# A change to a kernel

A Trainium2 kernel in raw Bass. Each change is traced through the code before it is run; then its result is given, and at the end why.

## The inputs

From the reference program:

~~~python
D_MODEL = 1024
BATCH = 1
SEQ = 128
DEPTH = 2
DEC_BATCH = 1
DEC_SEQ = 512
PAST_LEN = 128
GRID_W = 64
N_EVEN = (DEPTH + 1) // 2
N_ODD = DEPTH // 2
CHUNK = 128
Q_BLOCK = 128
EPS = 1e-6
RET_HEADS = 8
RET_DK = 64
RET_DV = 128
RET_Q = RET_HEADS * RET_DK
RET_V = RET_HEADS * RET_DV
SSM_D_INNER = 1024
SSM_HEADDIM = 64
SSM_HEADS = SSM_D_INNER // SSM_HEADDIM
SSM_GROUPS = 4
SSM_RATIO = SSM_HEADS // SSM_GROUPS
SSM_STATE = 128
SSM_XBC = SSM_D_INNER + 2 * SSM_GROUPS * SSM_STATE
HYB_IN = 2 * RET_Q + 2 * RET_V + SSM_D_INNER + SSM_XBC + SSM_HEADS
HYB_MIX = RET_V + SSM_D_INNER
ATT_HEADS = 16
ATT_KV_HEADS = 4
ATT_RATIO = ATT_HEADS // ATT_KV_HEADS
ATT_HD = 64
ATT_QKV = (ATT_HEADS + 2 * ATT_KV_HEADS) * ATT_HD
ROT_FREQS = ATT_HD // 4
ROPE_BASE = 10000.0
FFN_HIDDEN = 2816
kernel_name = 'hybrid_retention_ssd_gqa_prefix_dit_step'
~~~

The reference program's inputs, by name, type and shape:

~~~text
x_prompt: float32 [1, 128, 1024]
x_sample: float32 [1, 512, 1024]
state_ret: float32 [1, 1, 2, 8, 64, 128]
state_ssm: float32 [1, 1, 2, 16, 128, 64]
cache_attn_k: float32 [1, 1, 128, 4, 64]
cache_attn_v: float32 [1, 1, 128, 4, 64]
c: float32 [1, 1024]
c_ctx: float32 [1024]
w_mod: float32 [2, 1024, 6144]
b_mod: float32 [2, 6144]
norm_mix: float32 [2, 1024]
norm_ffn: float32 [2, 1024]
ffn_w_up: float32 [2, 1024, 5632]
ffn_conv_w: float32 [2, 3, 5632]
ffn_conv_b: float32 [2, 5632]
ffn_w_down: float32 [2, 2816, 1024]
hyb_w_in: float32 [1, 1024, 6160]
hyb_w_out: float32 [1, 2048, 1024]
ret_log_decay: float32 [1, 2, 8]
ret_gn_gain: float32 [1, 1024]
ssm_conv_w: float32 [1, 3, 2048]
ssm_conv_b: float32 [1, 2048]
ssm_a_log: float32 [1, 2, 16]
ssm_dt_bias: float32 [1, 2, 16]
ssm_d: float32 [1, 2, 16]
ssm_norm_gain: float32 [1, 1024]
attn_w_qkv: float32 [1, 1024, 1536]
attn_q_gain: float32 [1, 64]
attn_k_gain: float32 [1, 64]
attn_w_o: float32 [1, 1024, 1024]
~~~

## The kernel

This version passes the check below. Parts that the changes do not touch are left out, as marked.

~~~python
import concourse.bass as bass
from concourse import mybir
from contextlib import ExitStack
D_MODEL, SEQ, DEC, PAST = 1024, 128, 512, 128
KT = D_MODEL // 128
FFN = 2816
FT = FFN // 128
PARTS = [8, 7, 7]
FIRST = [0, 8, 15]
NCH = 5
TOK = 644
HALF = TOK // 2
# ... lines 13 to 17 left out
AH, AG, AR, AD = 16, 4, 4, 64
EPS = 1e-6
UNIT = 1024
RAW = 4
C_ID, C_TRIF, C_TRIB, C_NEGF, C_NEGB, C_IJF, C_IJB, C_ONES, C_ID2 = [128 * n for n in range(9)]
C_COMB = C_ID2 + 64
C_SIGN = C_COMB + 2
C_RPOS = C_SIGN + 1
C_EPS = C_RPOS + 4
C_ID32 = C_EPS + 1
C_ALL = C_ID32 + 32
# ... lines 29 to 59 left out
    both = np.stack([cos, sin], 0).reshape(2, 4, 128, 64)
    return np.ascontiguousarray(both.transpose(2, 0, 1, 3)).astype(np.float32)
def build(nc, a, o):
# ... lines 63 to 65 left out
    ADD, SUB, MUL, MAX, MIN = ALU.add, ALU.subtract, ALU.mult, ALU.max, ALU.min
    class Stage:
        pass
    stages, order = {}, []
    def stage(name, K, M, src, fm=True):
        s = Stage()
        s.name, s.K, s.M, s.src, s.fm = name, K, M, src, fm
        s.u0 = sum(t.M for t in order)
        s.f0 = sum(t.M for t in order if t.fm)
        stages[name] = s
# ... lines 76 to 88 left out
        for n, (first, K) in enumerate(zip(FIRST, PARTS)):
# ... lines 90 to 94 left out
    stage("wo", KT, 8, a["attn_o"])
    ffn_stages(1)
# ... lines 97 to 108 stand in the diff
        def S(name):
            if name not in sems:
                sems[name] = ctx.enter_context(nc.semaphore(name))
            return sems[name]
        def sb(name, shape, dt=F32):
            return ctx.enter_context(nc.sbuf_tensor(name, shape, dt))
        cst = sb("cst", [128, C_ALL])
        ident = cst[:, C_ID:C_ID + 128]
        tri = [cst[:, C_TRIF:C_TRIF + 128], cst[:, C_TRIB:C_TRIB + 128]]
        ones = cst[:, C_ONES:C_ONES + 128]
        eps = cst[:, C_EPS:C_EPS + 1]
        x = sb("x", [128, KT, TOK])
        raw = sb("raw", [128, RAW, UNIT])
# ... lines 122 to 124 left out
        cond_r = sb("cond_r", [128, KT, 128])
# ... lines 126 to 138 left out
        ssq, rs = sb("ssq", [128, TOK]), sb("rs", [128, 2, NCH])
        hf2 = sb("hf2", [128, 2, TOK])
# ... lines 141 to 143 left out
        sq, tn = u_sb, t_sb
# ... lines 145 to 151 left out
        A0 = nc.sbuf_base
# ... lines 153 to 166 left out
        A = Region(A0, A_BYTES)
# ... lines 168 to 170 left out
        bTM = A("bTM", [128, NCH, 512])
        daTM = A("daTM", [128, NCH, 128])
        cum_r = A("cum_r", [128, NCH, 128], F32R)
# ... lines 174 to 185 left out
        Tx = hf2[:, :, 0:640].rearrange("p b (c t) -> p b c t", c=NCH)
        inter = nc.alloc_sbuf_tensor_at("inter", [128, 2, 4, 128], F32, offset=cond_at)
        sout = nc.alloc_sbuf_tensor_at("sout", [128, 2, 2, 4, 64], F32, offset=modrow_at)
# ... lines 189 to 194 stand in the diff
        qkT = A("qkT", [128, 8, TOK])
        kTM, vTM = A("kTM", [128, NCH, 512]), A("vTM", [128, NCH, 1024])
        gT = A("gT", [128, KT, TOK])
# ... lines 198 to 214 left out
        A = Region(A0, A_BYTES)
# ... lines 216 to 237 left out
        A = Region(A0, A_BYTES)
        hid_hi, hid_lo = A("hid_hi", [128, 8, TOK], F32R), A("hid_lo", [128, 8, TOK], F32R)
        ps = ctx.enter_context(nc.psum_tensor("ps", [128, 8, 512], F32))
        def pj(f):
            return ps[:, 2 * (f % 2):2 * (f % 2) + 2, 0:HALF]
        flat = ps[:, :, :].rearrange("p b c -> p (b c)")
        TP = flat[:, 2048:2048 + 640].rearrange("p (c t) -> p c t", c=NCH)
        B6, B7 = flat[:, 3072:3584], flat[:, 3584:4096]
# ... lines 246 to 267 left out
        MA = stages["modA"].M
        def sp_unit(sp, s, r, j):
# ... lines 270 to 277 stand in the diff
            if b >= UNITS:
                return
# ... lines 280 to 286 stand in the diff
                return
            n, i = KOF[b] * 128, b
            dve.wait_ge(S("w_hi"), i + 1 - MA + 4 * j)
            dve.tensor_tensor(w_lo[:, i % 2, 0:n], raw[:, b % RAW, 0:n], w_hi[:, i % 2, 0:n].bitcast(F32),
                              SUB).then_inc(S("w_lo"), 1)
# ... lines 292 to 299 left out
        def pe_unit(pe, s, r, j, X, used=None):
            b, f = s.u0 + r, s.f0 + r
            pe.wait_ge(S("w_lo"), b + 1 - MA + 2 * j)
            if f >= 2 or not isinstance(j, int):
                pe.wait_ge(S(f"pj_read{f % 2}"), f // 2 + j)
            for k in range(s.K):
                last = pe_tile(pe, s, r, k, b, f, X)
                if used and k < s.K - 1:
                    last.then_inc(S(used), 1)
# ... lines 309 to 321 stand in the diff
                    pe_begin(pe, s, r)
                low = None
# ... lines 324 to 330 left out
                if k == s.K - 1:
                    last.then_inc(S("pe_unit"), 1)
        def evac_wait(eng, s, r, j, step=4):
            eng.wait_ge(S("pe_unit"), s.u0 + r + 1 + step * j)
        def tp_read(s, r):
# ... lines 336 to 340 left out
        def tp_free(pe, t):
            pe.wait_ge(S("tp_read"), t)
        def tp_full(eng, t):
            eng.wait_ge(S("tp_full"), t + 1)
        H, HID = (h_hi, h_lo), (hid_hi, hid_lo)
# ... lines 346 to 361 stand in the diff
            slot = q % 2
            pe.wait_ge(S("mod_rows"), q + 1)
            for c in range(4):
                at = COLS0 + 8 * q + 2 * c
                last = pe.matmul(B7[:, at:at + 2], modrow[:, slot, c * 128:(c + 1) * 128],
                                 cst[:, C_COMB:C_COMB + 2], start=True, stop=True)
            last.then_inc(S("mod_cols"), 1)
        def pe_modA(pe):
# ... lines 370 to 381 stand in the diff
            if q >= 2:
# ... lines 383 to 394 stand in the diff
            act_split(act, MA)
        ALL_MODS = modT[:, :, :, :].rearrange("p l m g -> p (l m) g")
        ALL_BIAS = bmod[:, :, :].rearrange("p l m -> p (l m)")
        QA = 8
# ... lines 399 to 404 left out
        def sp_half(sp, i):
            for k in range(2):
                h = 2 * i + k
                if h >= 2:
                    sp.wait_ge(S("mod_mac"), 2 * (h - 1))
                sp.dma_start(mrawA[:, k, :], a["w_modB"][i:i + 1, :, k * 512:(k + 1) * 512].rearrange("a p n -> (a p) n")
                             ).then_inc(S(f"ld_half{k}"), 16)
        def sp_mod(sp, m):
            if m >= 4 * QA + 2:
                sp.wait_ge(S("mod_mac"), 4 * (m - 1))
            sp.dma_start(mrawB[:, m % 2, :], a["w_modB"][m:m + 1].rearrange("a p n -> (a p) n")).then_inc(S(f"ld_mod{m % 2}"), 16)
        def dve_mod_unit(dve, i):
            q, r = i // 4, i % 4
            for k in range(2):
                if i < 4 * QA:
                    w = mrawA[:, k, :]
                    dve.wait_ge(S(f"ld_half{k}"), 16 * (i + 1))
                else:
                    w = mrawB[:, i % 2, k * 512:(k + 1) * 512]
                    dve.wait_ge(S(f"ld_mod{i % 2}"), 16 * ((i - 4 * QA) // 2 + 1))
                for g in range(2):
                    n = 4 * i + 2 * k + g
                    c, acc = csil[:, 2 * r + k, g:g + 1], macc(q)[:, g, :]
                    if r == 0 and k == 0:
                        ins = dve.tensor_scalar(acc, w, c, None, MUL)
                    else:
                        dve.wait_ge(S("mod_mac"), n - 1)
                        ins = dve.scalar_tensor_tensor(acc, w, c, acc, MUL, ADD)
                    ins.then_inc(S("mod_mac"), 1)
            if r == 3:
                flip = flipA if q < QA else flipB
                if q:
                    dve.wait_ge(S("mod_part"), q)
                for g in range(2):
                    dve.wait_ge(S("mod_mac"), 4 * i + 3 + g)
                    dve.transpose(flip[:, 512 * g:512 * g + 512], macc(q)[:, g, :]).then_inc(S("mod_flip"), 1)
                dve.wait_ge(S("mod_flip"), 2 * q + 2)
                dve.tensor_reduce(part[:, q, :, :], flip[:, :].rearrange("p (g b c) -> p g b c", g=2, c=32), AX.X, ADD
                                  ).then_inc(S("mod_part"), 1)
# ... lines 444 to 450 left out
        def dve_mod(dve, name, cols):
# ... lines 452 to 459 left out
            else:
                src = B7[:, COLS0 + 2 * t0:COLS0 + 2 * t1].rearrange("p (m g) -> p m g", g=2)
                dve.tensor_tensor(ALL_MODS[:, t0:t1, :], src,
                                  ALL_BIAS[:, t0:t1].unsqueeze(2).to_broadcast([128, t1 - t0, 2]), ADD).then_inc(S("mod"), 1)
# ... lines 464 to 473 left out
        NORMS = ["norm00", "normS", "norm01", "norm10", "norm11"]
        APPLIED = ["norm00", "normS", "retT", "norm01", "norm10", "norm11"]
# ... lines 476 to 485 stand in the diff
            if name in WIDE and k == KT - 1:
                act.wait_ge(S("sq_add"), SQ0[name] + k - 1)
                if ready_a:
                    act.wait_ge(*ready_a)
                act.activation(sq[:, 1, half(0)], src_k[:, half(0)], ACT.Square).then_inc(S("sq_a"), 1)
                if ready:
                    act.wait_ge(*ready)
                act.activation(sq[:, 1, half(1)], src_k[:, half(1)], ACT.Square).then_inc(S("sq"), 1)
# ... lines 494 to 498 left out
            act.activation(sq[:, k % 2, :], src_k, ACT.Square).then_inc(S("sq"), 1)
        def dve_add_square(dve, name, k):
            n = SQ0[name] + k
            dve.wait_ge(S("sq"), KT * NORMS.index(name) + k + 1)
            if n:
                dve.wait_ge(S("sq_add"), n)
            if k == 0:
                dve.tensor_copy(ssq[:, :], sq[:, 0, :]).then_inc(S("sq_add"), 1)
            else:
                dve.tensor_tensor(ssq[:, :], ssq[:, :], sq[:, k % 2, :], ADD).then_inc(S("sq_add"), 1)
        MS = flat[:, 2048 + 640:2048 + 640 + NCH]
        def pe_ms(pe, name, use):
            pe.wait_ge(S("sq_add"), SQ0[name] + KT)
            tp_free(pe, use)
            for c in range(NCH):
                last = pe.matmul(MS[:, c:c + 1], ssq[:, chunk(c)], ones[:, 0:1], start=True, stop=True)
            last.then_inc(S("ms"), 1)
        def pe_wide(pe, name):
# ... lines 517 to 542 stand in the diff
        def act_warm(act):
# ... lines 544 to 553 stand in the diff
        GROUPS = ((PROMPT, 0), (SAMPLE, 128))
        def dve_apply(dve, name, src, scale, shift, hook=None):
            n0, wide = KT * APPLIED.index(name), name in WIDE
            def scaled(k):
                d = k
                if k == 0 and n0:
                    dve.wait_ge(S("h_hi"), n0)
# ... lines 561 to 567 stand in the diff
                dve.wait_ge(S("h_hi"), n0 + k + 1)
                for (c0, c1), at in GROUPS:
                    hi = h_hi[:, k, c0:c1].bitcast(F32)
                    if shift is None:
                        ins = dve.tensor_tensor(h_lo[:, k, c0:c1], tn[:, k % 2, c0:c1], hi, SUB)
# ... lines 573 to 597 stand in the diff
                    hi = h_hi[:, k, c0:c1]
                    if shift is None:
                        ins = act.activation(hi, tn[:, k % 2, c0:c1], ACT.Copy)
# ... lines 601 to 607 left out
        def act_conv_in(act, s, r, j, cw):
# ... lines 609 to 611 left out
            act.activation(two(u_sb[:, r % 2, :]), pj(s.f0 + r), ACT.Copy).then_inc(S("cv_u"), 1)
            act.activation(two(t_sb[:, r % 2, :]), pj(s.f0 + r), ACT.Identity, bias=cw[:, r + 4 * j, 3:4] if isinstance(j, int) else cw[:, ds(r + 4 * j, 1), 3],
                           scale=cw[:, r + 4 * j, 1:2] if isinstance(j, int) else cw[:, ds(r + 4 * j, 1), 1]).then_inc(tp_read(s, r), 1)
# ... lines 615 to 632 left out
        def pe_T(pe, name, i, src, ready):
            pe.wait_ge(*ready)
            tp_free(pe, tp_base[name] + i)
            for c in range(NCH):
                last = pe.transpose(TP[:, c, :], src[:, chunk(c)], ident)
            last.then_inc(S("tp_full"), 1)
        def dve_T(dve, name, i, dst):
            tp_full(dve, tpf_base[name] + i)
            dve.tensor_copy(dst, TP).then_inc(S("tp_read"), 1)
        PIECES = [(0, 0, 0, 128, 0), (1, 0, 130, HALF, 130), (1, 1, 0, 320, HALF)]
        def dve_residual(dve, s, r, gate, first=False):
# ... lines 644 to 650 left out
            ins.then_inc(tp_read(s, r), 1)
        def act_out_stage(act, s, norm=None):
            for r in range(s.M):
# ... lines 654 to 656 left out
                if norm:
                    f = s.f0 + r
                    act_square(act, norm, r, x[:, r, :], (tp_read(s, r), f // 2 + 1), (S("res_a"), WIDE.index(norm) if r == s.M - 1 else 0))
# ... lines 660 to 671 stand in the diff
                if not norm or r < s.M - 1:
                    dve_split(dve, s.u0 + r + 2)
                else:
                    dve_add_square(dve, norm, r - 1)
                dve_residual(dve, s, r, gate, norm and r == s.M - 1)
                if units is not None:
                    dve_mod_unit(dve, units + r)
                dve_late(dve, s, r)
                if r in hooks:
                    hooks[r]()
                if norm and 0 < r < s.M - 1:
                    dve_add_square(dve, norm, r - 1)
# ... lines 684 to 764 left out
        def dve_dt(dve):
# ... lines 766 to 768 left out
            def step(ins):
                n[0] += 1
                ins.then_inc(S("da"), 1)
                dve.wait_ge(S("da"), n[0])
            dve.wait_ge(tp_read(s, 0), s.f0 // 2 + 1)
# ... lines 774 to 778 left out
            step(dve.scalar_tensor_tensor(sT[:, 1, :], sT[:, 1, :], -1.0, da2[:, :], ADD, SUB))
            step(dve.tensor_tensor(da1[:, :], da1[:, :], sT[:, 0, :], ADD))
            step(dve.tensor_tensor(da1[:, :], da1[:, :], sT[:, 1, :], SUB))
# ... lines 782 to 788 stand in the diff
            return ("Y0", 0) if p == 0 else ("Y", p - 1)
        def tp_at(use):
            return tp_base[use[0]] + use[1]
# ... lines 792 to 795 left out
        def pe_bT(pe, r):
            pe_T(pe, BT[r][0], BT[r][1], bcT[:, r, :], (S("silu"), 9 + r))
        def pe_G(pe, g):
# ... lines 799 to 802 left out
            last.then_inc(S("tp_full"), 1)
        def pe_cum(pe):
            pe.wait_ge(S("tp_read"), tp_base["da"] + 1)
            for c in range(NCH):
# ... lines 807 to 861 stand in the diff
                        dst = sT[:, r % 2, :]
                    else:
# ... lines 864 to 872 stand in the diff
            dve.tensor_scalar(ncum[:, :, :, :], CUM, -1.0, None, MUL)
# ... lines 874 to 883 stand in the diff
                for r in range(8):
# ... lines 885 to 899 stand in the diff
        LOADS = ((0, 0), (0, 1), None, (1, 0), (1, 1))
        def load_bank(n):
            return flat[:, 512 * (n % 2):512 * (n % 2) + 512].rearrange("p (c t) -> p c t", c=4)
        def pe_decay(pe, p, i):
# ... lines 904 to 907 left out
            def pick(r, d):
                row = 32 * d + 2 * p + r
# ... lines 910 to 921 left out
        def act_decay(act, p, i):
# ... lines 923 to 926 left out
            for b in range(4):
                (r, d), c = (LOADS[i], b) if LOADS[i] else ((b // 2, b % 2), 4)
                ins = act.activation(E[2 * (p % 2) + r][:, d, c, :], load_bank(n)[:, b, :], ACT.Exp,
                                     bias=ncum[:, c, d, 2 * p + r:2 * p + r + 1])
# ... lines 931 to 952 left out
        def pe_out(pe, p, chunks):
# ... lines 954 to 966 left out
            if chunks[-1] == NCH - 1:
                last.then_inc(S("tp_full"), 1)
        def pe_ssd(pe):
# ... lines 970 to 976 stand in the diff
                if p < PAIRS:
# ... lines 978 to 992 left out
        def act_ssd(act):
            act.wait_ge(S("cum_d"), 2)
            act_G(act, 1)
            for p in range(PAIRS + 1):
                if p < PAIRS:
                    g, at = p // 2, 2 * (p % 2)
# ... lines 999 to 1018 left out
        def dve_ssd(dve):
            dve.wait_ge(S("ld_s0"), 16)
            for p in range(PAIRS):
# ... lines 1022 to 1045 left out
                for d in range(2):
                    dve.tensor_tensor(inter[:, d, :, :].rearrange("p c (h v) -> p c h v", h=2),
                                      ITP[:, :, d, :].rearrange("p c (h v) -> p c h v", h=2),
                                      ecum[:, 1:5, d, hs].unsqueeze(3).to_broadcast([128, 4, 2, 64]), MUL).then_inc(S("ssd_sc"), 1)
                dve.wait_ge(S("ssd_v"), 5 * p + 5)
                for d in range(2):
                    dve.wait_ge(S("ssd_sc"), 2 * p + d + 1)
                    if d:
                        dve.wait_ge(S("ssd_t"), 2 * p + 1)
# ... lines 1055 to 1061 stand in the diff
                xh = xs_chunks(p).rearrange("p c (h v) -> p c h v", h=2)
                def scaled(out, by):
                    pool.tensor_tensor(out.rearrange("p c (h v) -> p c h v", h=2), xh, by, MUL).then_inc(S("ssd_v"), 1)
# ... lines 1065 to 1070 left out
                for d in range(2):
                    at = 32 * d + 2 * p
# ... lines 1073 to 1154 left out
        def act_last_g(act):
# ... lines 1156 to 1158 left out
            act.activation(two(gT[:, 7, :]), pj(s.f0 + 7), ACT.Silu).then_inc(tp_read(s, 7), 1)
        def dve_ret_in(dve):
            for n, name in enumerate(("qk", "v", "g")):
                s = stages[name]
                for r in range(7 if name == "g" else 8):
# ... lines 1164 to 1167 left out
                    elif 4 <= i < 12:
                        dve_T(dve, "v", i - 4, vTM[:, :, (i - 4) * 128:(i - 3) * 128])
                    if name == "qk" and r == 2:
                        dve_rstd(dve, "normS")
# ... lines 1172 to 1178 stand in the diff
                for h in range(RH):
                    last = act.activation(m[:, h, :], cst[:, at:at + 128], ACT.Exp, scale=lrow[:, d * 8 + h:d * 8 + h + 1])
# ... lines 1181 to 1183 left out
            act.activation(rtot[:, :, :], lpair[:, :, :], ACT.Exp, scale=128.0).then_inc(S("ret_set"), 1)
# ... lines 1185 to 1191 left out
        def pe_ret(pe):
            all_read(pe, stages["wo_ssm"].f0 + 8)
            pe.wait_ge(S("tp_read"), tp_base["normS"] + 1)
            for p in range(4):
# ... lines 1196 to 1199 left out
                for e in range(2):
                    rows = slice(64 * e, 64 * e + 64)
# ... lines 1202 to 1213 left out
                for e in range(2):
                    rows = slice(64 * e, 64 * e + 64)
# ... lines 1216 to 1229 left out
        def act_ret(act):
# ... lines 1231 to 1233 left out
            with act.Fori(0, 4) as p:
                for d in range(2):
                    for e in range(2):
                        act.activation(kw[:, d, :, 64 * e:64 * e + 64], kTM[:, :, ds(p * 128 + 64 * e, 64)], ACT.Copy,
                                       scale=rdec[:, 2 + d, ds(2 * p + e + 8 * d, 1)]).then_inc(S("ret_kw"), 1)
# ... lines 1239 to 1363 left out
        def act_flip(act, n):
# ... lines 1365 to 1370 left out
            else:
                for e in range(2):
                    for half in range(2):
                        to = K2h[64 * half:64 * half + 64, 2 * n + e, :, :]
# ... lines 1375 to 1460 left out
                    dve.tensor_copy(vtok[:, :, (i - 2) * 128:(i - 1) * 128], TP).then_inc(S("tp_read"), 1)
# ... lines 1462 to 1473 left out
        PART_OF = ((0, 2), (2, 3), (3, 4), (4, 5))
# ... lines 1475 to 1483 left out
        def pe_att(pe):
            t0 = tp_base["att"]
            def scores(n):
                g, c, r = place(n)
                b0, b1 = blocks(c)
# ... lines 1489 to 1507 left out
            def values(u, part):
                g, c, _ = place(AR * u)
                b0, b1 = blocks(c)
                p0, p1 = PART_OF[part]
# ... lines 1512 to 1585 left out
        def dve_att(dve):
# ... lines 1587 to 1590 left out
            def share(u):
                dve.wait_ge(S("at_e"), AR * u + AR)
                at = AR * (u % 2)
# ... lines 1594 to 1600 left out
                dve.tensor_copy(PT[:, u % 2, 0:nb, r, :], TP[:, 0:nb, :]).then_inc(S("tp_read"), 1)
# ... lines 1602 to 1633 left out
        def pool_att(pool):
            for u in range(N_ATT // AR):
                at = AR * (u % 2)
# ... lines 1637 to 1639 left out
                pool.tensor_tensor(dg[:, u % 2, :, :], ident.unsqueeze(1).to_broadcast([128, AR, 128]),
                                   prs[:, at:at + AR].unsqueeze(2).to_broadcast([128, AR, 128]), MUL).then_inc(S("at_d"), 1)
        def gate(l, part):
            return lambda k, g: modcol(l, part, k, g)
        def gain(l, w):
            return lambda k, g: gains[:, l, w, k, g:g + 1]
        N_SMALL = 9
        block = ctx.enter_context(nc.Block())
# ... lines 1648 to 1665 stand in the diff
            for s in order[1:]:
                if s.name == "xs":
                    for r in range(8):
                        sp_unit(sp, s, r, 0)
                        if r == 1:
                            for t, src in small:
                                sp.dma_start(t, src).then_inc(S("ld_small"), 16)
                    continue
                if s.name == "bc":
                    sp.dma_start(s0[:, :, :, :], a["s_ssm"]).then_inc(S("ld_s0"), 16)
                if s.name in ("z", "qk", "v", "g", "wo_ssm", "wo_ret") or s.name[:3] in ("up0", "dn0"):
                    for r in range(s.M):
                        sp_unit(sp, s, r, 0)
                        b = s.u0 + r - stages["qk"].u0
                        if b - 3 == i and i < 4 * QA:
                            if i == 0:
                                sp.wait_ge(S("ssd_t"), SH)
                            sp_half(sp, i)
                            i += 1
                        late = s.u0 + r - 4
# ... lines 1686 to 1698 stand in the diff
                    sp.dma_start(kpast[:, :, :], a["k_past"]).then_inc(S("ld_kpast"), 16)
                    sp.wait_ge(S("hid_ready"), FT)
                    sp.dma_start(vpast[:, :], a["v_past"]).then_inc(S("ld_vpast"), 16)
# ... lines 1702 to 1756 left out
        def _(dve):
# ... lines 1758 to 1770 left out
            dve_ret_in(dve)
# ... lines 1772 to 1778 stand in the diff
            dve_out_stage(dve, stages["wo_ret"], gate(0, 2), "norm01", None, {4: lambda: dve_mod(dve, "modC", MA // 4 + 2)})
            dve_rstd(dve, "norm01")
            dve_apply(dve, "norm01", x, gain(0, 1), gate(0, 3), lambda: dve_split(dve, stages["wo_ret"].u0 + 9))
# ... lines 1782 to 1803 left out
        def _(pe):
# ... lines 1805 to 1809 left out
            pe_stage(pe, stages["wo_ssm"], H, hready("normS"), {2: lambda: pe_mod_sum(pe, 0, 2)})
            pe_ret(pe)
# ... lines 1812 to 1829 stand in the diff
                pe_stage(pe, stages[f"dn1{n}"], HID, ("hid_ready", s.p0))
# ... lines 1831 to 1843 left out
def kernel(x_prompt, x_sample, state_ret, state_ssm, cache_attn_k, cache_attn_v, c, c_ctx,
# ... lines 1845 to 1851 left out
    A = {}
# ... lines 1853 to 1865 left out
    for at in range(0, 128, 32):
# ... lines 1867 to 1879 left out
    for at in range(0, 128, 64):
# ... lines 1881 to 1899 left out
    ins, arrays = {}, {}
# ... lines 1901 to 1903 left out
        ins[name] = nc.dram_tensor(f"in_{name}", v.shape, f, kind="ExternalInput").ap()
# ... lines 1905 to 1914 left out
~~~

## The check

Each version is built for the chip and then run in the instruction-level simulator with its race detector on. The run must end, and the outputs must be finite and agree with the reference within bounds. A version can fail by a data race, a semaphore race, a deadlock, NaN or inf, wrong values, a read of memory that it has not written, or a refusal by the build. The simulator fills memory that was never written with NaN and refuses most reads of bytes that still belong to an earlier tile.

## Change 1, to the kernel above

~~~diff
--- before.py
+++ after.py
@@ -97,12 +97,12 @@
     KOF = [s.K for s in order for _ in range(s.M)]
     UNITS = len(KOF)
     tp_base, tpf_base, n, full = {}, {}, 0, 0
-    for name, uses in (("norm00", 1), ("xs", 8), ("da", 1), ("b0", 1), ("cumT", 1), ("b", 3), ("G01", 2), ("G2", 1),
+    for name, uses in (("norm00", 1), ("da", 1), ("xs", 8), ("b", 4), ("G01", 2), ("G2", 1),
                        ("Y0", 1), ("G3", 1), ("Y", 7), ("k", 4), ("v", 8), ("normS", 1), ("retT", 8), ("norm01", 1),
                        ("norm10", 1), ("qkv", 12), ("att", AG * NCH * AR), ("norm11", 1)):
         tp_base[name], tpf_base[name] = n, full
         n += uses
-        full += 0 if name in ("norm00", "norm01", "norm10", "norm11") else uses
+        full += uses
     ctx = ExitStack()
     with ctx:
         sems = {}
@@ -189,6 +189,7 @@
         W = Region(early, A0 + A_BYTES - early)
         daT, da1, da2 = W("daT", [128, TOK]), hf2[:, 0, :], hf2[:, 1, :]
         sT = W("sT", [128, 2, TOK])
+        modw = nc.alloc_sbuf_tensor_at("modw", [128, 16 - RAW, UNIT], F32, offset=A0)
         mrawA = nc.alloc_sbuf_tensor_at("mrawA", [128, 2, 512], F32, offset=cond_at)
         maccA = nc.alloc_sbuf_tensor_at("maccA", [128, 2, 512], F32, offset=modrow_at)
         A = Region(mark, A0 + A_BYTES - mark)
@@ -270,8 +271,8 @@
             b = s.u0 + r
             if b >= MA + RAW or not isinstance(j, int) or j:
                 sp.wait_ge(S("w_lo"), b - RAW + 1 - MA + 4 * j)
-            elif b >= RAW:
-                sp.wait_ge(S("pe_unit"), b - RAW + 1)
+            else:
+                sp.wait_ge(S("pe_unit"), b - MA + 1)
             sp.dma_start(raw[:, b % RAW, 0:s.K * 128],
                          s.src[ds(r + 4 * j, 1)].rearrange("a p n -> (a p) n")).then_inc(S(f"w_in{b % RAW}"), 16)
         def act_split(act, b, j=0):
@@ -280,7 +281,7 @@
             n, i = KOF[b] * 128, b
             if i >= MA + 2:
                 act.wait_ge(S("pe_unit"), b - 1 + 4 * j)
-            act.wait_ge(S(f"w_in{b % RAW}"), 16 * (b // RAW + 1) + 16 * j)
+            act.wait_ge(S(f"w_in{b % RAW}"), 16 * ((b - MA) // RAW + 2) + 16 * j)
             act.activation(w_hi[:, i % 2, 0:n], raw[:, b % RAW, 0:n], ACT.Copy).then_inc(S("w_hi"), 1)
         def dve_split(dve, b, j=0):
             if b >= UNITS:
@@ -309,13 +310,15 @@
             last.then_inc(S("pe_unit"), 1)
         SKEW = ((0, 0), (1, 0), (0, 1), (1, 1), (0, 2), (0, 3), (1, 2), (0, 4), (0, 5), (1, 3), (0, 6), (0, 7),
                 (1, 4), (1, 5), (1, 6), (1, 7))
+        LATER = ((0, 0), (0, 1), (0, 2), (0, 3), (1, 0), (1, 1), (1, 2), (0, 4), (0, 5), (1, 3), (1, 4), (0, 6), (0, 7),
+                 (1, 5), (1, 6), (1, 7))
         def pe_begin(pe, s, r):
             b, f = s.u0 + r, s.f0 + r
             pe.wait_ge(S("w_lo"), b + 1 - MA)
             if f >= 2:
                 pe.wait_ge(S(f"pj_read{f % 2}"), f // 2)
         def pe_first(pe, units, X, ready):
-            steps = SKEW if len(units) == 2 else [(0, k) for k in range(units[0][0].K)]
+            steps = (LATER if units[0][0].name == "wo_ssm" else SKEW) if len(units) == 2 else [(0, k) for k in range(units[0][0].K)]
             for n, k in steps:
                 s, r = units[n]
                 if k == 0:
@@ -346,16 +349,19 @@
         def rows_at(q):
             return flat[:, 1024 + 512 * (q % 2):1536 + 512 * (q % 2)]
         COLS0 = 320
+        def sp_modA(sp, m):
+            to, done = (raw[:, m, :], S(f"w_in{m}")) if m < RAW else (modw[:, m - RAW, :], S(f"ld_modA{m}"))
+            sp.dma_start(to, a["w_modA"][m:m + 1].rearrange("a p n -> (a p) n")).then_inc(done, 16)
         def pe_mod_unit(pe, m):
             q, r = m // 4, m % 4
-            b = stages["modA"].u0 + m
-            pe.wait_ge(S(f"w_in{b % RAW}"), 16 * (b // RAW + 1))
+            w = raw[:, m, :] if m < RAW else modw[:, m - RAW, :]
+            pe.wait_ge(S(f"w_in{m}") if m < RAW else S(f"ld_modA{m}"), 16)
             if r == 0 and q >= 2:
                 pe.wait_ge(S("mod_rows"), q - 1)
             for k in range(2):
                 kk = 2 * r + k
                 row = 32 * (kk % 4)
-                last = pe.matmul(rows_at(q)[row:row + 32, :], cond_r[:, kk, 0:32], raw[:, b % RAW, k * 512:(k + 1) * 512],
+                last = pe.matmul(rows_at(q)[row:row + 32, :], cond_r[:, kk, 0:32], w[:, k * 512:(k + 1) * 512],
                                  start=(kk < 4), stop=(kk >= 4))
             last.then_inc(S("pe_unit"), 1)
         def pe_mod_cols(pe, q):
@@ -370,12 +376,14 @@
             pe.wait_ge(S("cond"), 2)
             for m in range(MA):
                 pe_mod_unit(pe, m)
-                if m == 5:
+                if m == 6:
                     pe.wait_ge(S("ld_cst"), 16)
-                if m % 4 == 1 and m > 4:
+                if m % 4 == 2 and m > 4:
                     pe_mod_cols(pe, m // 4 - 1)
-                if m == 10:
+                if m == 11:
                     pe_wide(pe, "norm00")
+                if m == 13:
+                    pe_spread(pe, "norm00")
             pe_mod_cols(pe, MA // 4 - 1)
         def act_rows(act, q):
             act.wait_ge(S("pe_unit"), 4 * q + 4)
@@ -383,12 +391,14 @@
                 act.wait_ge(S("mod_cols"), q - 1)
             act.activation(modrow[:, q % 2, :], rows_at(q), ACT.Copy).then_inc(S("mod_rows"), 1)
         def act_modA(act):
-            act.wait_ge(S("ld_x"), 16)
             for k in range(KT):
+                act.wait_ge(S(f"ld_x{k}"), 16)
                 act_square(act, "norm00", k, x[:, k, :])
-                if k in (1, 5):
+                if k in (1, 6):
                     act_rows(act, k // 4)
-            act.wait_ge(S("ld_cst"), 16)
+                if k == 6:
+                    act.wait_ge(S("ld_cst"), 16)
+                    act_warm(act)
             act_root(act, "norm00")
             act_rows(act, 2)
             act_rows(act, 3)
@@ -476,10 +486,11 @@
         WIDE = [p for p in NORMS if p != "normS"]
         STEP0, SQ0, TN0 = {}, {}, {}
         for p in NORMS:
-            STEP0[p] = sum(2 if q in WIDE else 1 for q in NORMS[:NORMS.index(p)])
+            STEP0[p] = NORMS.index(p)
             SQ0[p] = sum(KT - 1 if q in WIDE else KT for q in NORMS[:NORMS.index(p)])
             TN0[p] = sum(KT for q in NORMS[:NORMS.index(p)])
-        rbc = hf2[:, 0, :]
+        QC = TOK // 4
+        MSQ, rq = B6[:, 0:QC], hf2[:, 0, 0:QC]
         def half(hh):
             return slice(hh * HALF, (hh + 1) * HALF)
         def act_square(act, name, k, src_k, ready=None, ready_a=None):
@@ -517,26 +528,31 @@
             i = NORMS.index(name)
             tp_free(pe, tp_base[name])
             pe.wait_ge(S("sq_add"), SQ0[name] + KT - 1)
-            for hh in range(2):
-                pe.matmul(ps[:, 4 + hh, 0:HALF], ones, ssq[:, half(hh)], start=True, stop=False)
-            for hh in range(2):
-                if hh == 0:
+            for q in range(4):
+                pe.matmul(MSQ[32 * q:32 * q + 32, :], ones[:, 0:32], ssq[:, QC * q:QC * q + QC], start=True, stop=False)
+            for q in range(4):
+                if q == 0:
                     pe.wait_ge(S("sq_a"), WIDE.index(name) + 1)
-                else:
+                elif q == 2:
                     pe.wait_ge(S("sq"), KT * (i + 1))
-                pe.matmul(ps[:, 4 + hh, 0:HALF], ones, sq[:, 1, half(hh)], start=False, stop=True).then_inc(S("ms"), 1)
+                last = pe.matmul(MSQ[32 * q:32 * q + 32, :], ones[:, 0:32], sq[:, 1, QC * q:QC * q + QC], start=False, stop=True)
+            last.then_inc(S("ms"), 1)
         def pe_spread(pe, name):
             pe.wait_ge(S("rstd"), STEP0[name] + 1)
             tp_free(pe, tp_base[name])
+            if name in WIDE:
+                for q, c0, c1 in ((0, 0, QC), (1, QC, 2 * QC), (2, 2 * QC, 3 * QC), (3, 3 * QC, 512), (3, 512, TOK)):
+                    last = pe.matmul(flat[:, 2048 + c0:2048 + c1], ident[:, 32 * q:32 * q + 1].to_broadcast([128, 128]),
+                                     rq[:, c0 - QC * q:c1 - QC * q], start=True, stop=True)
+                last.then_inc(S("tp_full"), 1)
+                return
             for c in range(NCH):
                 last = pe.matmul(TP[:, c, :], rs[:, 1, c:c + 1].to_broadcast([128, 128]), ident, start=True, stop=True)
             last.then_inc(S("tp_full"), 1)
         def act_root(act, name):
             if name in WIDE:
-                for hh in range(2):
-                    act.wait_ge(S("ms"), STEP0[name] + hh + 1)
-                    act.activation(rbc[:, half(hh)], ps[:, 4 + hh, 0:HALF], ACT.Sqrt, bias=eps,
-                                   scale=1.0 / D_MODEL).then_inc(S("root"), 1)
+                act.wait_ge(S("ms"), STEP0[name] + 1)
+                act.activation(rq, MSQ, ACT.Sqrt, bias=eps, scale=1.0 / D_MODEL).then_inc(S("root"), 1)
                 return
             act.wait_ge(S("ms"), STEP0[name] + 1)
             act.activation(rs[:, 0, :], MS, ACT.Sqrt, bias=eps, scale=1.0 / D_MODEL).then_inc(S("root"), 1)
@@ -544,10 +560,8 @@
             act.activation(warm[:, :], eps, ACT.Sqrt)
         def dve_rstd(dve, name):
             if name in WIDE:
-                for hh in range(2):
-                    dve.wait_ge(S("root"), STEP0[name] + hh + 1)
-                    dve.reciprocal(rbc[:, half(hh)], rbc[:, half(hh)]).then_inc(S("rstd"), 1)
-                dve.wait_ge(S("rstd"), STEP0[name] + 2)
+                dve.wait_ge(S("root"), STEP0[name] + 1)
+                dve.reciprocal(rq, rq).then_inc(S("rstd"), 1)
                 return
             dve.wait_ge(S("root"), STEP0[name] + 1)
             dve.reciprocal(rs[:, 1, :], rs[:, 0, :]).then_inc(S("rstd"), 1)
@@ -561,7 +575,8 @@
                 if d >= 2:
                     dve.wait_ge(S("h_ready"), n0 + k - 2 + 1)
                 for (c0, c1), at in GROUPS:
-                    by = rbc[:, c0:c1] if wide else flat[:, 2048 + at:2048 + at + c1 - c0]
+                    p0 = 2048 + (c0 if wide else at)
+                    by = flat[:, p0:p0 + c1 - c0]
                     ins = dve.scalar_tensor_tensor(tn[:, d % 2, c0:c1], src[:, k, c0:c1], scale(k, int(at > 0)), by, MUL, MUL)
                 ins.then_inc(S("tn"), 1)
             def low(k):
@@ -573,25 +588,23 @@
                     else:
                         ins = dve.scalar_tensor_tensor(h_lo[:, k, c0:c1], tn[:, k % 2, c0:c1], shift(k, int(at > 0)), hi, ADD, SUB)
                 ins.then_inc(S("h_ready"), 1)
-            if not wide:
-                tp_full(dve, tpf_base[name])
+            tp_full(dve, tpf_base[name])
             for k in range(KT + 1):
                 if k < KT:
                     scaled(k)
-                if k == KT and hook and not wide:
-                    hook()
                 if k:
                     low(k - 1)
+                if k == 4 and hook and not wide:
+                    hook()
                 if k == 1 and hook and wide:
                     hook()
             dve.memset(ssq[:, 0:1], 0.0).then_inc(S("tp_read"), 1)
         def act_apply(act, name, scale=None, shift=None, hook=None, used=None):
             wide = name in WIDE
             for k in range(KT):
-                if used and k == KT - 1:
+                if used and k == 4:
                     hook()
-                    hook = None
-                elif used:
+                elif used and k < 4:
                     act.wait_ge(S(used), k + 1)
                 act.wait_ge(S("tn"), TN0[name] + k + 1)
                 for g, ((c0, c1), at) in enumerate(GROUPS):
@@ -660,12 +673,12 @@
                     if r == s.M - 2:
                         act_warm(act)
         LATE = [("wo_ret", r) for r in range(7)]
-        for n, k in enumerate((8, 8, 4)):
+        for n, k in enumerate((8, 8, 5)):
             LATE += [(f"up0{n}", r) for r in range(1, 2 * PARTS[n], 2)] + [(f"dn0{n}", r) for r in range(k)]
-        assert len(LATE) == 81 - 4 * QA
+        assert len(LATE) == 82 - 4 * QA
         def dve_late(dve, s, r):
             if (s.name, r) in LATE:
-                dve_mod_unit(dve, 4 * QA - 1 + LATE.index((s.name, r)))
+                dve_mod_unit(dve, 4 * QA - 2 + LATE.index((s.name, r)))
         def dve_out_stage(dve, s, gate, norm=None, units=None, hooks={}):
             all_read(dve, s.f0)
             for r in range(s.M):
@@ -782,7 +795,9 @@
             dve.wait_ge(S("set"), 6)
             step(dve.tensor_scalar(daT[:, :], da1[:, :], dtp[:, 2:3], None, MUL))
             assert n[0] == 7
-        BT = [("b0", 0), ("b", 0), ("b", 1), ("b", 2)]
+        BT = [("b", r) for r in range(4)]
+        CUMT = ((slice(0, 4), B7[0:64, 0:512].rearrange("p (c t) -> p c t", c=4)),
+                (slice(4, 5), B6[0:64, 320:448].rearrange("p (c t) -> p c t", c=1)))
         GU = [("G01", 0), ("G01", 1), ("G2", 0), ("G3", 0)]
         CUM, TOT = B6[:, 0:160].rearrange("p (c d h) -> p c d h", c=NCH, d=2), B6[:, 160:320].rearrange("p (c d h) -> p c d h", c=NCH, d=2)
         def yuse(p):
@@ -807,55 +822,58 @@
                 for d in range(2):
                     pe.matmul(CUM[:, c, d, :], tri[d], daTM[:, c, 64 + 32 * d:64 + 32 * d + SH], start=True, stop=True)
             pe.matmul(TOT, ones, daTM[:, :, 64:128].rearrange("p c (d h) -> p c d h", d=2)[:, :, :, 0:SH],
-                      start=True, stop=True).then_inc(S("cum"), 1)
-            tp_free(pe, tp_base["cumT"])
+                      start=True, stop=True)
             for c in range(NCH):
                 for d in range(2):
-                    last = pe.matmul(TP[32 * d:32 * d + 32, c, :], daTM[:, c, 64 + 32 * d:96 + 32 * d], tri[d],
+                    last = pe.matmul(CUMT[c // 4][1][32 * d:32 * d + 32, c % 4, :], daTM[:, c, 64 + 32 * d:96 + 32 * d], tri[d],
                                      start=True, stop=True)
-            last.then_inc(S("tp_full"), 1)
+            last.then_inc(S("cumT"), 1)
         def pe_ssd_in(pe):
             xs_, bc = stages["xs"], stages["bc"]
             pe_first(pe, ((stages["dt"], 0), (xs_, 0)), H, hready("norm00"))
             for r in range(1, 8):
                 pe_unit(pe, xs_, r, 0, H)
-                if r >= 2:
+                if r == 1:
+                    pe_T(pe, "da", 0, daT[:, :], (S("da"), 7))
+                else:
                     pe_T(pe, "xs", r - 2, sT[:, r % 2, :], (S("silu"), r - 1))
+                if r == 3:
+                    pe_cum(pe)
             for r in range(8):
                 pe_unit(pe, bc, r, 0, H)
                 if r < 2:
                     pe_T(pe, "xs", 6 + r, sT[:, r, :], (S("silu"), 7 + r))
-                elif r == 2:
-                    pe_T(pe, "da", 0, daT[:, :], (S("da"), 7))
-                    pe_bT(pe, 0)
-                elif r == 3:
-                    pe_cum(pe)
-                elif r < 7:
-                    pe_bT(pe, r - 3)
-                if r >= 6:
+                elif r < 6:
+                    pe_bT(pe, r - 2)
+                else:
                     pe_G(pe, r - 6)
         def act_G(act, g):
             tp_full(act, tpf_at(GU[g]))
             act.activation(bcT[:, g, 0:640].rearrange("p (c t) -> p c t", c=NCH), TP, ACT.Copy).then_inc(S("tp_read"), 1)
         def act_cum(act):
-            act.wait_ge(S("cum"), 1)
+            act.wait_ge(S("cumT"), 1)
             act.activation(ecum[:, :, :, :], CUM, ACT.Exp)
             act.activation(etot[:, :, 0, :], TOT[:, 1:4, 0, :], ACT.Exp)
             for k in range(3):
                 ins = act.activation(etot[:, k, 1, :], TOT[:, 4 - k, 1, :], ACT.Exp)
             ins.then_inc(S("cum_e"), 1)
+            for cs, part_ in CUMT:
+                ins = act.activation(cum_r[0:64, cs, :], part_, ACT.Copy)
+            ins.then_inc(S("cum_e"), 1)
+        def act_wdt(act):
             act.wait_ge(S("cum_d"), 1)
             act.activation(wdt[:, :, :, :], wdt[:, :, :, :], ACT.Exp).then_inc(S("cum_e"), 1)
-            tp_full(act, tpf_base["cumT"])
-            act.activation(cum_r[0:64, :, :], TP[0:64, :, :], ACT.Copy).then_inc(S("cum_e"), 1)
         def act_ssd_in(act):
             for name in ("xs", "bc"):
                 s = stages[name]
                 for r in range(8):
                     c = s.c0 + r
                     evac_wait(act, s, r, 0)
-                    act_split(act, s.u0 + r + 2)
+                    if name == "xs" or r < 7:
+                        act_split(act, s.u0 + r + 2)
                     act_conv_in(act, s, r, 0, sconv[:, c - r:c - r + 8, :])
+                    if name == "bc" and r == 7:
+                        act_split(act, s.u0 + r + 2)
                     if name == "xs":
                         if r >= 2:
                             act.wait_ge(S("tp_full"), tpf_base["xs"] + r - 1)
@@ -864,9 +882,11 @@
                         dst = bcT[:, r, :]
                     act.wait_ge(S("cv_done"), c + 1)
                     act.activation(dst, t_sb[:, r % 2, :], ACT.Silu).then_inc(S("silu"), 1)
-                    if name == "bc" and r == 3:
+                    if name == "xs" and r == 3:
                         act_cum(act)
-                    if name == "bc" and r == 7:
+                    if name == "xs" and r == 4:
+                        act_wdt(act)
+                    if name == "bc" and r == 6:
                         act_G(act, 0)
         def dve_cum(dve):
             dve.wait_ge(S("cum_e"), 1)
@@ -874,10 +894,14 @@
             dve.tensor_copy(wdt[:, :, :, :], TOT).then_inc(S("cum_c"), 1)
             dve.wait_ge(S("cum_c"), 1)
             dve.tensor_tensor(wdt[:, :, :, :], wdt[:, :, :, :], CUM, SUB).then_inc(S("cum_d"), 1)
+            dve.wait_ge(S("cum_e"), 2)
+            for cs, part_ in CUMT:
+                ins = dve.tensor_tensor(cum_r[64:128, cs, :], part_, cum_r[0:64, cs, :].bitcast(F32), SUB)
+            ins.then_inc(S("cum_lo"), 1)
+        def dve_wdt(dve):
             dve.wait_ge(S("cum_e"), 3)
             dve.tensor_tensor(wdt[:, :, :, :], wdt[:, :, :, :],
                               daTM[:, :, 0:64].rearrange("p c (d h) -> p c d h", d=2)[:, :, :, 0:SH], MUL).then_inc(S("cum_d"), 1)
-            dve.tensor_tensor(cum_r[64:128, :, :], TP[0:64, :, :], cum_r[0:64, :, :].bitcast(F32), SUB).then_inc(S("tp_read"), 1)
         def dve_ssd_in(dve):
             for name in ("xs", "bc"):
                 s = stages[name]
@@ -885,15 +909,17 @@
                     dve_split(dve, s.u0 + r + 2)
                     dve_conv(dve, s, r, 0, sconv[:, s.c0:s.c0 + 8, :])
                     i = s.c0 + r - 2
-                    if 0 <= i < 8:
+                    if i == -1:
+                        dve_T(dve, "da", 0, daTM[:, :, :])
+                    elif 0 <= i < 8:
                         dve_T(dve, "xs", i, xs_chunks(i))
-                    elif name == "bc" and r == 3:
+                    elif 8 <= i < 12:
+                        q = i - 8
+                        dve_T(dve, BT[q][0], BT[q][1], bTM[:, :, q * 128:(q + 1) * 128])
+                    if i == 2:
                         dve_cum(dve)
-                    elif name == "bc" and 2 <= r < 7:
-                        if r == 2:
-                            dve_T(dve, "da", 0, daTM[:, :, :])
-                        q = max(r - 3, 0)
-                        dve_T(dve, BT[q][0], BT[q][1], bTM[:, :, q * 128:(q + 1) * 128])
+                    if i == 3:
+                        dve_wdt(dve)
         KVP = flat[:, 1024:2048].rearrange("p (s d v) -> p s d v", s=4, d=2)
         ITP = flat[:, 3072:4096].rearrange("p (c d v) -> p c d v", c=4, d=2)
         PAIRS = SH // 2
@@ -970,7 +996,7 @@
             all_read(pe, stages["bc"].f0 + 8)
             pe.wait_ge(S("cum_e"), 3)
             pe.wait_ge(S("cum_d"), 2)
-            pe.wait_ge(S("tp_read"), tp_base["cumT"] + 1)
+            pe.wait_ge(S("cum_lo"), 1)
             pe.wait_ge(S("set"), 4)
             pe.wait_ge(S("ld_s0"), 16)
             for p in range(PAIRS + 1):
@@ -1055,7 +1081,7 @@
                     dve.tensor_tensor(Tx[:, p % 2, 1:5, :], Tx[:, p % 2, 1:5, :], inter[:, d, :, :], ADD).then_inc(S("ssd_t"), 1)
                 weigh(1)
         def pool_ssd(pool):
-            pool.wait_ge(S("tp_read"), tp_base["cumT"] + 1)
+            pool.wait_ge(S("tp_read"), tp_base["xs"] + 8)
             pool.wait_ge(S("cum_d"), 2)
             pool.wait_ge(S("set"), 6)
             for p in range(PAIRS):
@@ -1172,7 +1198,8 @@
                     if n + r == 0:
                         dve.wait_ge(S("st_ssm0"), 32)
                         dve.wait_ge(S("st_ssm1"), 32)
-                    dve_mod_unit(dve, 8 * n + r)
+                    if 8 * n + r < 22:
+                        dve_mod_unit(dve, 8 * n + r)
         def act_ret_setup(act):
             act.wait_ge(S("pe_unit"), stages["wo_ssm"].u0 + 8)
             for d, (m, at) in enumerate(((mTf, C_IJF), (mTb, C_IJB))):
@@ -1648,18 +1675,18 @@
         @block.sync
         def _(sp):
             sp.dma_start(cond[:, :, :], a["cond"]).then_inc(S("ld_cond"), 16)
-            modA = stages["modA"]
             small = [(ssmgain[:, :], a["ssm_gain"]), (gngain[:, :], a["gn_gain"]), (fconv[:, :, :, :], a["ffn_conv"]), (sconv[:, :, :], a["ssm_conv"]),
                      (dtp[:, 0:2], a["dt_params"]), (lpair[:, :, :], a["decay_pair"]),
                      (lrow[:, :], a["decay"].partition_broadcast(128)), (drow[:, :, :], a["ssm_d"].partition_broadcast(128)),
                      (qkgain[:, :, :], a["qk_gain"].partition_broadcast(128))]
             assert len(small) == N_SMALL
             for u in range(MA):
-                sp_unit(sp, modA, u, 0)
-                if u == 3:
-                    sp.dma_start(x[:, :, :], a["x"]).then_inc(S("ld_x"), 16)
+                sp_modA(sp, u)
+                if 1 <= u < 1 + KT:
+                    sp.dma_start(x[:, u - 1, :], a["x"][:, u - 1, :]).then_inc(S(f"ld_x{u - 1}"), 16)
+                if u == 4:
                     sp.dma_start(cst[:, :], a["consts"]).then_inc(S("ld_cst"), 16)
-                if u == 6:
+                if u == 10:
                     sp.dma_start(bmod[:, :, :], a["b_mod"]).then_inc(S("ld_bias"), 16)
                     sp.dma_start(norms[:, :, :, :], a["norms"]).then_inc(S("ld_bias"), 16)
             m, i = 4 * QA, 0
@@ -1686,13 +1713,14 @@
                         if late == stages["wo_ret"].u0:
                             sp.wait_ge(S("ret_y"), RH)
                             sp.wait_ge(S("ret_kv"), 4)
-                        for t, rt in LATE[1:]:
+                        for t, rt in LATE[2:]:
                             if stages[t].u0 + rt == late:
                                 sp_mod(sp, m)
                                 m += 1
                     continue
                 if s.name == "kv":
-                    assert m == 80
+                    sp_mod(sp, m)
+                    assert m == 79
                     sp.wait_ge(S("mod_part"), 20)
                     sp.wait_ge(S("h_ready"), KT * (APPLIED.index("retT") + 1))
                     sp.dma_start(rope[:, :, :, :], a["rope"]).then_inc(S("ld_rope"), 16)
@@ -1772,7 +1800,7 @@
             dve.wait_ge(S("mod_part"), 5)
             dve_apply(dve, "normS", xsy, lambda k, g: ssmgain[:, k:k + 1], None, lambda: dve_split(dve, stages["g"].u0 + 9))
             dve_mod(dve, "modB", MA // 4 + 1)
-            dve_out_stage(dve, stages["wo_ssm"], gate(0, 2), None, 23)
+            dve_out_stage(dve, stages["wo_ssm"], gate(0, 2), None, 22)
             dve_ret_setup(dve)
             dve_ret(dve)
             dve_ret_out(dve)
@@ -1812,18 +1840,21 @@
             pe_ret_out(pe)
             pe_stage(pe, stages["wo_ret"], H, hready("retT"), {4: lambda: pe_mod_sum(pe, 2, 8)})
             pe_wide(pe, "norm01")
+            pe_spread(pe, "norm01")
             for n in range(3):
                 s = stages[f"up0{n}"]
                 pe_stage(pe, s, H, hready("norm01") if n == 0 else None)
                 pe_stage(pe, stages[f"dn0{n}"], HID, ("hid_ready", s.p0),
                          {6: lambda: pe_mod_sum(pe, 8, 20)} if n == 2 else None)
             pe_wide(pe, "norm10")
+            pe_spread(pe, "norm10")
             pe_qkv(pe)
             pe_att(pe)
             pe.wait_ge(S("at_empty"), 1)
             pe.wait_ge(S("at_lo"), NCH * AG)
             pe_stage(pe, stages["wo"], H)
             pe_wide(pe, "norm11")
+            pe_spread(pe, "norm11")
             for n in range(3):
                 s = stages[f"up1{n}"]
                 pe_stage(pe, s, H, hready("norm11") if n == 0 else None)
~~~

### Trace

1. Hunks in order.
- tp tables: "da" moves before "xs", "b" becomes 4, "cumT" goes, and wide norms count in `full`.
- `modw` is placed at A0 (12 units, 48 KiB per partition).
- `sp_unit` and `act_split` get new waits; `LATER` is added.
- `sp_modA`/`pe_mod_unit` use `ld_modA{m}`; `x` loads per k on `ld_x{k}`.
- `pe_modA`/`act_modA` are reordered.
- Wide norms go through `MSQ` (bank 6), `rq` and `pe_spread` (banks 4, 5).
- The normS apply hooks move to k == 4.
- `LATE` and the mod units shift by one.
- The cumT product moves to B7/B6 with `cumT` and `cum_lo`; `act_wdt`/`dve_wdt` are split off.
- The `pool_ssd` wait changes, and three late `pe_spread` calls are added.

2. Raw ring. MA is 16 (four row groups; `modw` holds 16-RAW). Units 0..3 give `w_in0..3` 16 each. Unit b=16 waits `pe_unit >= 1`, the reader of slot 0, and raises w_in0 to 32; `act_split` asks 16*((16-16)//4+2)=32. At b=19 the wait is 4, and b=20 takes the `w_lo` branch and needs 48. PE's wait for 16 precedes the refill. The counts agree.

3. Does `modw` meet another owner of region A? Its DMAs start at once and PE reads end at pe_unit 16. Among the printed users, `daTM`, `bTM`, `sT` and `cum_r` are first written after norm00's projections, hence after all 16 units. What the `set` instructions write is left out; an early fill in that range would collide, but no printed line shows one.

4. Modulation order, by hand. PE m=6 takes cols(0), m=10 cols(1), m=11 `pe_wide`, m=13 `pe_spread`, m=14 cols(2). ACT does rows 0 after k=1 (pe_unit 4), rows 1 after k=6 (pe_unit 8), square 7, root, then rows 2 (pe_unit 12, mod_cols 1) and rows 3 (pe_unit 16, mod_cols 2). PE m=12 needs mod_rows 2, given at k=6. The spread needs `rstd`, which needs root, which needs `ms` from m=11; none needs unit 13 or later. DVE must reach `dve_rstd` before any wait on the last columns. Those call lines are left out, though the printed norm01 sequence runs rstd directly before apply.

5. `pe_wide`. QC=161. Four outputs at partitions 0, 32, 64, 96 lie in bank 6, each in its own quadrant. Does one start=True erase another's partial sum? The Trainium skill's PSUM page says first_mm clears one bank over the quadrants written, so the four groups are independent. q=0,1 cover columns 0:322, half 0, guarded by `sq_a`; q=2 waits `sq` for half 1. All 128 rows of `MSQ` are written before Sqrt reads them.

6. `pe_spread`. Identity column 32q, broadcast, picks row 32q of `rq`. The ranges 0:161, 161:322, 322:483, 483:512 and 512:644 split at 2048+512=2560, the bank edge. The starts sharing bank 4 clear bits, not data, and nothing accumulates later. `by` has one PSUM operand; x and the scale are in SBUF. The closing memset still supplies one `tp_read` per norm, and the spread now supplies the `tp_full` that the changed `full` expects.

7. Counters. STEP0 is now the index: ms, root and rstd rise once per norm, normS included. TP order on PE: norm00, da (xs r=1), xs 0..5 (r=2..7), xs 6,7 (bc r=0,1), b 0..3 (r=2..5), G (r=6,7). That is the table's order. ACT at xs r=2 waits tp_full >= 2+1, the first xs transpose; it fits.

8. `da` earlier: PE at xs r=1 waits `da` 7. `dve_ssd_in` contains no dt call and now reads it at i=-1, and the earlier code also needed dt before its bc r=2, so dt must precede the whole function. `pe_cum` waits tp_read 2, which is da's copy. `CUMT` overwrites B7 at 0:512, including the modA columns from 320; DVE must have read those for norm00's scales before these projections could exist.

9. Bank 6 holds CUM, TOT and CUMT chunk 4. ACT raises `cum_e` to 1 and then still reads bank 6 for that chunk, while `dve_cum` waits only `cum_e >= 1` and reads CUM. Can both read bank 6 at once? The PSUM page counts even reads by two engines as a collision. `dve_cum`, however, stands at i=2, xs r=4, after `dve_conv` of r=4. That consumes `u_sb`/`t_sb` r=4, which ACT writes in `act_conv_in` r=4, after the whole of `act_cum` (r=3). ACT's queue is strict FIFO by the same page. The placement closes the question; CUMT itself waits `cum_e` 2.

10. Waits in that loop: `act_wdt` (xs r=4) needs cum_d 1 from DVE r=4, which needs only ACT's r=4 conversion and split, already issued. `dve_wdt` (r=5) needs cum_e 3. PE in `pe_ssd` waits cum_e 3, cum_d 2, cum_lo 1. Pool now waits xs+8 and cum_d 2, which cover xs and wdt; its outputs' addresses are left out.

11. normS hook at k=4: h_hi 4..7 are overwritten without `used` waits. The printed DVE hook splits g.u0+9, and the matching ACT split waits pe_unit g.u0+8, the whole g stage, so old reads are over. Dropping `hook = None` matters only if a left-out line calls the hook again. `LATER` lists all 16 steps in rising k per unit, and (1,0) follows (0,3), matching the later split.

12. Mod units: ret_in 0..21, wo_ssm 22..29, LATE from 30. Length 7+(8+8)+(7+8)+(7+5)=50, ending at 79. SP: `LATE[2:]` has 48 entries; dn02 r=4 would need late = u0+4, one past the loop, so 47 fire, m = 79, then `sp_mod(79)` in kv and the assert holds. `sp_half(31)` at wo_ret r=2 waits for unit 30 at wo_ret r=0, whose split uses that same r=2 load, issued just before. Unit 79 precedes PE's hook at r=6.

13. Weighing: every printed count, bank and wait closes. The riskiest new access is ACT's chunk-4 read of bank 6 beside `dve_cum`, closed by `dve_conv` of r=4 preceding it. The remaining doubt lies in left-out lines: early writes under `modw`, DVE's order around `dve_rstd`, and a possible second hook call. The forecast is a pass.

Verdict before the run: it passes the check (chance of passing: 75 in 100).

### Result

The version passed the check. It also gave the right result on a Trainium2 chip.

## Why change 1 passed

A near version failed with a data race:

~~~text
PsumBankConflict: PSUM bank conflict (core 0): PE WRITE(ps) and the earlier PE WRITE(ps) both use PSUM bank 4, partitions 0-31, and nothing orders them: the earlier instruction is PE instruction #45 and engine PE is only synchronized with PE instructions through #40. PSUM collision: two Tensor Engine matmuls from different row tiles (stationary operands at SBUF partitions 0 and 32, tiling mode 32x128) write the same PSUM bank quadrant (partitions 0-127 and 0-127) without ordering. The PE array runs different row tiles of one tiling mode concurrently; on trn2 this is NRT error 1004 (PSUM_COLLISION) at 4 or more fp32 columns per matmul and silently wrong sums at 1-2 columns.
[cut]
~~~

From that version to this one (the hunks that bear on the fault; 6 others are left out):

~~~diff
--- before.py
+++ after.py
@@ -543,7 +543,6 @@
             if name in WIDE:
                 for q, c0, c1 in ((0, 0, QC), (1, QC, 2 * QC), (2, 2 * QC, 3 * QC), (3, 3 * QC, 512), (3, 512, TOK)):
-                    rows = slice(32 * q, 32 * q + 32)
-                    last = pe.matmul(flat[:, 2048 + c0:2048 + c1], cst[rows, C_COMB:C_COMB + 1].to_broadcast([32, 128]),
-                                     rq[rows, c0 - QC * q:c1 - QC * q], start=True, stop=True)
+                    last = pe.matmul(flat[:, 2048 + c0:2048 + c1], ident[:, 32 * q:32 * q + 1].to_broadcast([128, 128]),
+                                     rq[:, c0 - QC * q:c1 - QC * q], start=True, stop=True)
                 last.then_inc(S("tp_full"), 1)
                 return
~~~

The weakest place is the wide branch of `pe_spread`. Its five matmuls, with no wait between them, write banks 4 and 5; `q` 0 to 2 and the first `q == 3` piece share bank 4.

The near version took its operands from `cst[rows, ...]` and `rq[rows, ...]`, with `rows = slice(32 * q, 32 * q + 32)`. Each matmul was then a 32-row tile. The message names stationary operands at SBUF partitions 0 and 32 in mode 32x128, both writing bank 4: by those partitions, likely `q == 0` and `q == 1`.

The deciding rule stands in the message and in the PSUM page of the Trainium skill: different row tiles of one tiling mode must not write one bank quadrant unordered, and the hardware does not prevent it.

Here `ident[:, 32 * q:32 * q + 1].to_broadcast([128, 128])` and `rq[:, ...]` span all 128 partitions, so every matmul uses the whole array and no second row tile exists. The one nonzero row selects `rq` row 32q. The other rows must be finite, since they are multiplied by zero; `pe_wide` writes all four 32-partition groups of `MSQ`, and `act_root` fills all of `rq`.

Those four groups of `pe_wide` are column tiles in separate quadrants, which the same page allows in one bank. No chip run of the near version is shown.

The trace in hindsight. The forecast was right. Step 6 bears on the deciding place but only partly closes it: it recounts the five ranges, the bank edge and the start bits, and never asks whether the operands form different row tiles.

Step 10 is false in "which needs only ACT's r=4 conversion and split": before `cum_d` reaches 1, DVE at `r == 4` also waits in `dve_T` for `tp_full` 5 and in `dve_cum` for `cum_e` 1. Both come from work issued earlier.

The pass settles the doubts left open in steps 3, 4 and 11: early fills under `modw`, the place of `dve_rstd`, a second hook call. Step 9 rested on the left-out body of `dve_conv`, and steps 4 and 8 on left-out call lines.

To carry over. When several matmuls fill pieces of one PSUM bank with no wait between them, check which SBUF partitions each stationary operand spans: 32-row slices at different starts are different row tiles that may collide, while 128-row operands are not.
